# A change to a kernel

A Trainium2 kernel in raw Bass. Each change is traced through the code before it is run; then its result is given, and at the end why.

## The inputs

From the reference program:

~~~python
D_MODEL = 1024
BATCH = 1
SEQ = 128
DEPTH = 1
DEC_BATCH = 1
DEC_SEQ = 512
PAST_LEN = 128
GRID_W = 64
RMS_EPS = 1e-6
DN_HEADS = 8
DN_DK = 128
DN_DV = 128
DN_WK = DN_HEADS * DN_DK
DN_WV = DN_HEADS * DN_DV
DN_CONV = 3
DN_CHUNK = 64
NA_HEADS = 8
NA_HD = 64
NA_W = NA_HEADS * NA_HD
NA_KR = 8
NA_KC = 16
NA_QCB = 16
NA_SLAB = 32
NA_NCB = GRID_W // NA_QCB
FFN_HIDDEN = -(-8 * D_MODEL // (3 * 256)) * 256
OFF_Z = 2 * DN_WK + DN_WV
OFF_BETA = OFF_Z + DN_WV
OFF_A = OFF_BETA + 2 * DN_HEADS
OFF_NA = OFF_A + 2 * DN_HEADS
OFF_GATE = OFF_NA + 3 * NA_W
N_IN = OFF_GATE + 2 * D_MODEL
kernel_name = 'hybrid_deltanet_natten_dit_step'
_drawn_inputs = setup_inputs
def setup_inputs(seed: int = 0) -> dict:
    key = jax.random.key(seed)
    ks = jax.random.split(key, 26)
    f32 = jnp.float32
    D = D_MODEL
    def nrm(k, shape, s):
        return jax.random.normal(k, shape, f32) * s
    dt = jnp.exp(jax.random.uniform(ks[13], (DEPTH, 2, DN_HEADS), f32, math.log(1e-3), math.log(1e-1)))
    return {
        'x_prompt': nrm(ks[0], (BATCH, SEQ, D), 1.0),
        'x_sample': nrm(ks[1], (DEC_BATCH, DEC_SEQ, D), 1.0),
        'c': nrm(ks[2], (DEC_BATCH, D), 1.0),
        'cache_na_k': nrm(ks[3], (DEC_BATCH, DEPTH, PAST_LEN, NA_HEADS, NA_HD), 1.0),
        'cache_na_v': nrm(ks[4], (DEC_BATCH, DEPTH, PAST_LEN, NA_HEADS, NA_HD), 1.0),
        'state_dn': nrm(ks[5], (DEC_BATCH, DEPTH, 2, DN_HEADS, DN_DK, DN_DV), DN_DK ** -0.5),
        'c_ctx': nrm(ks[6], (D,), 1.0),
        'w_ada': nrm(ks[7], (DEPTH, D, 6 * D), 0.5 * D ** -0.5),
        'b_ada': nrm(ks[8], (DEPTH, 6 * D), 0.02),
        'norm1_g': 1.0 + nrm(ks[9], (DEPTH, D), 0.02),
        'w_in': nrm(ks[10], (DEPTH, D, N_IN), D ** -0.5),
        'dn_conv': nrm(ks[11], (DEPTH, DN_CONV, 2 * DN_WK + DN_WV), DN_CONV ** -0.5),
        'dn_a_log': jnp.log(jax.random.uniform(ks[12], (DEPTH, 2, DN_HEADS), f32, 1.0, 16.0)),
        'dn_dt_bias': dt + jnp.log(-jnp.expm1(-dt)),
        'dn_norm_g': 1.0 + nrm(ks[14], (DEPTH, DN_DV), 0.02),
        'w_pa': nrm(ks[15], (DEPTH, DN_WV, D), DN_WV ** -0.5),
        'na_qnorm_g': 1.0 + nrm(ks[16], (DEPTH, NA_HD), 0.02),
        'na_knorm_g': 1.0 + nrm(ks[17], (DEPTH, NA_HD), 0.02),
        'na_rpb': nrm(ks[18], (DEPTH, NA_HEADS, 2 * NA_KR - 1, 2 * NA_KC - 1), 0.1),
        'w_pb': nrm(ks[19], (DEPTH, NA_W, D), NA_W ** -0.5),
        'w_out': nrm(ks[20], (DEPTH, D, D), D ** -0.5),
        'norm2_g': 1.0 + nrm(ks[21], (DEPTH, D), 0.02),
        'ffn_w1': nrm(ks[22], (DEPTH, D, FFN_HIDDEN), D ** -0.5),
        'ffn_w3': nrm(ks[23], (DEPTH, D, FFN_HIDDEN), D ** -0.5),
        'ffn_w2': nrm(ks[24], (DEPTH, FFN_HIDDEN, D), FFN_HIDDEN ** -0.5),
    }
def setup_inputs(seed=0):
    import zlib
    import numpy as np
    out = dict(_drawn_inputs(seed))
    spreads = {}
    factors = {'cache_na_k': 5.32,
     'cache_na_v': 3.913,
     'state_dn': 6.653,
     'dn_norm_g': 26.873,
     'na_qnorm_g': 8.0,
     'na_knorm_g': 8.21,
     'na_rpb': 64.0,
     'norm2_g': 8.0}
    for name, (base, spread) in spreads.items():
        noise = np.random.default_rng([zlib.crc32(name.encode()), seed]).standard_normal(out[name].shape)
        drawn = base * np.exp(spread * noise) if base else spread * noise
        out[name] = jnp.asarray(drawn.astype(out[name].dtype))
    for name, factor in factors.items():
        out[name] = (out[name] * factor).astype(out[name].dtype)
    return out
~~~

## The kernel

This version passes the check below. Parts that the changes do not touch are left out, as marked.

~~~python
from contextlib import ExitStack
import numpy as np
import concourse.bass as bass
from concourse import mybir
F32 = mybir.dt.float32
ACT = mybir.ActivationFunctionType
ALU = mybir.AluOpType
AX = mybir.AxisListType
ds = bass.ds
P = 128
D = 1024
KD = D // P
CTX, LAT = 128, 512
TOK = LAT + CTX
NT = TOK // P
CT = LAT // P
EPS = 1e-6
H, DK = 8, 128
U = 2 * NT
OFF_Z = 3 * D
OFF_BETA = OFF_Z + D
OFF_NA = OFF_BETA + 4 * H
NA_H, NA_D = 8, 64
NA_W = NA_H * NA_D
OFF_GATE = OFF_NA + 3 * NA_W
FFN = 2816
KF = FFN // P
KP = NA_W // P
GRID_W, ROWS = 64, 8
KR, KC = 8, 16
# ... lines 31 to 55 left out
class Steps:
    def __init__(self, sem, names):
        self.sem, self.names, self.at = sem, names, {n: i + 1 for i, n in enumerate(names)}
        assert len(self.at) == len(names), names
        self.n, self.next = len(names), 0
    def done(self, ins, name):
        assert self.names[self.next % self.n] == name, (self.names[self.next % self.n], name)
        self.next += 1
        ins.then_inc(self.sem, 1)
    def value(self, turn, name):
        return (turn + 1) * self.n + self.at[name]
def wait_apart(e, passed, *waits):
    values = [value if isinstance(value, int) else e.to_reg(value) for _, value in waits]
    e.wait_ge(passed, 1)
    for (sem, _), value in zip(waits, values):
        e.wait_ge(sem, value)
# ... lines 72 to 82 left out
def act_steps():
    names = ["decay", "silu q", "silu k", "silu v", "square", "norm", "kq", "k rows", "L diag", "L pairs", "P5", "Y5", "P6", "Y6"]
    for s in range(NT):
        if s:
            names += [f"qs {s} {d}" for d in "fb"]
# ... lines 88 to 93 stand in the diff
    for n in (1, 2, 3, 4):
        names += [f"P{n}", f"X{n}", f"XT{n}"]
# ... lines 96 to 102 left out
UNITS = [(hh, c) for hh in range(2) for c in range(NT)]
NU = len(UNITS)
# ... lines 105 to 126 left out
def build(nc, A):
    top = ExitStack()
    with top:
        def sb(name, shape, stack=top):
            return stack.enter_context(nc.sbuf_tensor(name, shape, F32))
        def sem(name):
            return top.enter_context(nc.semaphore(name))
# ... lines 134 to 141 left out
        xT = sb("xT", [P, KD, TOK])
        hT = sb("hT", [P, KD, TOK])
        oT = sb("oT", [P, H, TOK])
# ... lines 145 to 150 stand in the diff
        w_in = A["w_in"][0].rearrange("(k p) n -> p k n", p=P)
# ... lines 152 to 157 left out
        vec_out = sem("vec_out")
# ... lines 159 to 179 left out
        strip = {k: sem(f"strip_{k}") for k in "qkvz"}
# ... lines 181 to 186 stand in the diff
        pe_dn = Steps(sem("pe_dn"), pe_steps())
# ... lines 188 to 200 stand in the diff
        nss_done = sem("nss_done")
# ... lines 202 to 207 left out
        pe_na = Steps(sem("pe_na"), pe_na_steps())
        act_na = Steps(sem("act_na"), act_na_steps())
# ... lines 210 to 219 stand in the diff
        sq2_done = sem("sq2_done")
# ... lines 221 to 227 left out
        pe_f1 = Steps(sem("pe_f1"), ["a0", "b0", "a1", "b1"])
        act_f1 = Steps(sem("act_f1"), ["a0", "a1"])
        dve_f1 = Steps(sem("dve_f1"), ["h0", "h1"])
        ld_f2 = [sem(f"ld_f2{i}") for i in range(2)]
        pe_f2 = Steps(sem("pe_f2"), ["m0", "m1", "turn 0", "turn 1"])
        dve_f2 = Steps(sem("dve_f2"), ["x0", "x1"])
        act_f2 = Steps(sem("act_f2"), ["y0", "y1"])
# ... lines 235 to 239 left out
        WA = sb("WA", [P, 4, KD, P], work)
        start = work.enter_context(ExitStack())
        xin = sb("xin", [P, NT, D], start)
        rows = sb("rows", [P, 2, P], start)
# ... lines 244 to 292 left out
        orm = sb("orm", [P, NT], dn)
# ... lines 294 to 300 stand in the diff
        nrms = sb("nrms", [P, 2, NT, NA_H], na)
        nrn = sb("nrn", [P, 2, NT, NA_H], na)
        ngain = sb("ngain", [P, 2, NA_D], na)
        ck = sb("ck", [P, NA_W], na)
        cv = sb("cv", [P, NA_W], na)
        win = sb("win", [P, CT, 3 * KC], na)
        bias = sb("bias", [P, 2, ROWS, 3 * KC], na)
# ... lines 308 to 321 left out
        na.close()
        work.close()
        late = top.enter_context(ExitStack())
        act = sb("act", [P, KF, TOK], late)
# ... lines 326 to 331 stand in the diff
        dg2 = sb("dg2", [P, NT, P], late)
        xo = sb("xo", [P, 2, TOK], late)
# ... lines 334 to 336 left out
        SEG = ((0, LAT), (LAT, CTX))
        def wide(w):
            return w[:, :, :, :].rearrange("p s k c -> p (s k c)").rearrange("p (k c) -> p k c", k=KD)
# ... lines 340 to 342 left out
        def _(e):
            e.dma_start(sq_c[:, :, :], A["squares"].rearrange("p (a b) -> p a b", a=6)).then_inc(ld_const, 16)
            e.dma_start(lv_c[:, :, :], A["levels"].rearrange("p (a b) -> p a b", b=32)).then_inc(ld_const, 16)
            e.dma_start(rows[0:48, 0, :], A["b_ada"][0].rearrange("(r c) -> r c", c=P)).then_inc(ld_vec, 16)
            e.dma_start(rows[48:56, 0, :], A["norm1_g"][0].rearrange("(r c) -> r c", c=P)).then_inc(ld_vec, 16)
            e.dma_start(rows[56:64, 0, :], A["norm2_g"][0].rearrange("(r c) -> r c", c=P)).then_inc(ld_vec, 16)
            e.dma_start(rows[64:65, 0, :], A["dn_norm_g"]).then_inc(ld_vec, 16)
            e.dma_start(rows[65:73, 0, :], A["c"][0].rearrange("(r c) -> r c", c=P)).then_inc(ld_vec, 16)
            e.dma_start(rows[73:81, 0, :], A["c_ctx"].rearrange("(r c) -> r c", c=P)).then_inc(ld_vec, 16)
            e.dma_start(rows[0:72, 1, :], A["dn_conv"][0].rearrange("t (r c) -> (t r) c", c=P)).then_inc(ld_vec, 16)
            for t in range(NT):
                src = A["x_sample"][0, t * P:(t + 1) * P, :] if t < CT else A["x_prompt"][0]
# ... lines 355 to 360 left out
            with e.Fori(1, 4) as i:
                for s in range(4):
                    if s % 2 == 0:
                        e.wait_ge(ada_mm, i * 2 + (s // 2 - 1))
                    e.dma_start(WA[:, s, :, :], w_ada[:, :, ds((i * 4 + s) * P, P)]).then_inc(ld_wa[s], 16)
            for kind in "qkv":
                off = "qkv".index(kind) * D
                e.dma_start(W[:, slot[kind], :, :], w_in[:, :, off:off + P]).then_inc(ld_w[kind], 16)
            def head(h, more):
                for d in range(2):
                    e.wait_ge(pe_dn.sem, pe_dn.value(h - 1, f"ks {NT - 1} b"))
                    e.wait_ge(dve_dn.sem, dve_dn.value(h - 1, f"S {NT - 2} b"))
                    e.dma_start(S[:, d, :], A["state_dn"][0, 0, d, ds(h, 1), :, :].rearrange("o k v -> k (o v)")).then_inc(ld_S, 16)
                e.wait_ge(strip["z"], h + 1)
                e.dma_start(W[:, slot["z"], :, :], w_in[:, :, ds(OFF_Z + h * P, P)]).then_inc(ld_w["z"], 16)
                if more:
                    for kind in "qkv":
                        off = "qkv".index(kind) * D
                        e.wait_ge(strip[kind], h + 1)
                        e.dma_start(W[:, slot[kind], :, :], w_in[:, :, ds(off + (h + 1) * P, P)]).then_inc(ld_w[kind], 16)
# ... lines 381 to 399 stand in the diff
            e.dma_start(rpb_dram[0:1, 32:32 + NA_H * RPB], A["na_rpb"][0].rearrange("h a b -> (h a b)").unsqueeze(0)).then_inc(rpb_pad, 16)
            e.wait_ge(rpb_pad, 48)
            shifted = rpb_dram[0:1, 31:32]
            shifted = bass.AP(shifted.tensor, shifted.offset, [[2 * KC - 1, NA_H * (2 * KR - 1)], [-1, KC], [1, 3 * KC]])
            e.dma_start(rpb_rows_dram[:, :].rearrange("c (r x) -> r c x", x=3 * KC), shifted).then_inc(rpb_rows, 16)
            e.wait_ge(dve_dn.sem, dve_dn.value(H - 1, "o out"))
# ... lines 406 to 419 stand in the diff
                    e.dma_start(bias[r * KC:(r + 1) * KC, hh, :, :], src.rearrange("c (r x) -> c r x", r=ROWS)).then_inc(ld_bias[hh], 16)
            for hh in range(2):
                bias_in(0, hh)
            e.wait_ge(proj_out, 3 * NT)
# ... lines 424 to 433 stand in the diff
            def pair(p, more):
                following = e.snap(p + 1) if more else None
                e.wait_ge(dve_na.sem, dve_na.value(p, "k rows"))
                e.dma_start(A["new_k"][0, 0].rearrange("t h d -> t (h d)")[:, ds(p * P, P)], krow_n[:, CT, :]).then_inc(st_k, 16)
                if more:
                    for hh in range(2):
                        e.wait_ge(pool_na.sem, pool_na.value(p, f"bias {hh}"))
                        bias_in(following, hh)
            with e.Fori(0, KP - 1) as p:
                pair(p, True)
# ... lines 444 to 456 stand in the diff
                e.dma_start(W[:, i, :, :], wo[:, :, (4 + i) * P:(5 + i) * P]).then_inc(ld_o[i], 16)
            f1 = [A[w][0].rearrange("(k p) n -> p k n", p=P) for w in ("ffn_w1", "ffn_w3")]
            f2 = A["ffn_w2"][0].rearrange("(k p) n -> p k n", p=P)
            def ffn_in(f, i):
                e.dma_start(W[:, i, :, :], f1[i % 2][:, :, ds((2 * f + i // 2) * P, P)]).then_inc(ld_f[i], 16)
# ... lines 462 to 486 left out
        def _(e):
# ... lines 488 to 532 left out
            def strip_mm(kind, k, h1):
                if k == 0:
                    e.wait_ge(ld_w[kind], h1 * 16)
                for b, (a, n) in enumerate(SEG):
                    m = e.matmul(ps[:, b, 0:n], W[:, slot[kind], k, :], hT[:, k, a:a + n], start=k == 0, stop=k == KD - 1, skip_group_check=True)
                if k == KD - 1:
                    m.then_inc(strip[kind], 1)
            e.wait_ge(vec_out, 1)
            for kind, before in (("q", None), ("k", "q"), ("v", "k")):
                if before:
# ... lines 543 to 563 stand in the diff
                for d in range(2):
                    e.matmul(ps[:, 2 + d, :], sq_c[:, (GT, LT)[d], :], gm[:, d * NT:d * NT + CT, :], start=True, stop=True)
# ... lines 566 to 572 stand in the diff
                wait(act_dn, "square")
                for w in range(2):
                    for t in range(NT):
                        m = e.matmul(ps[:, 7, 256 + w * NT + t:257 + w * NT + t], sqkq[:, t, w, :], sq_c[:, ONE, 0:1], start=True, stop=True, skip_group_check=True)
# ... lines 577 to 581 left out
                wait(act_dn, "silu v")
                for w in range(2):
                    for t in range(NT):
                        at = 1 + t * P + (t == CT)
                        src = kq[:, t, 0, :] if w == 0 else conv[:, 2, at:at + P]
# ... lines 587 to 607 stand in the diff
                    else:
                        wait(act_dn, "P5")
# ... lines 610 to 630 stand in the diff
                wait(pool_dn, "A")
# ... lines 632 to 660 left out
                filler(zfill, 99)
                wait(act_dn, f"v {NT - 1} f")
                for s in (0, 2):
                    for n in (s, s + 1):
# ... lines 665 to 670 stand in the diff
                    m = e.transpose(ps[:, 7, 272 + 2 * s:274 + 2 * s], arow[0:2, s * P:(s + 1) * P], sq_c[0:2, ID, 0:2])
                pe_dn.done(m, "ada")
                wait(dve_dn, "o normed")
                for t in range(NT):
                    dst = ps[:, 2, t * P:(t + 1) * P] if t < CT else ps[:, 3, 0:P]
                    m = e.transpose(dst, osum[:, t, :], IDN)
                pe_dn.done(m, "turn o")
            with e.Fori(0, H - 1) as h:
                head(h, True)
# ... lines 680 to 695 stand in the diff
            def pair(p):
                def wait(steps, name, turn=p):
                    e.wait_ge(steps.sem, steps.value(turn, name))
                def score(i):
# ... lines 700 to 702 left out
                    if i >= 2:
                        wait(dve_na, f"max {i - 2}")
# ... lines 705 to 710 left out
                wait(dve_na, "k rows")
                wait(act_na, "T lat", p - 1)
                wait(dve_na, "T ctx", p - 1)
                wait(act_na, "out", p - 1)
# ... lines 715 to 725 left out
                for i, (hh, c) in enumerate(UNITS):
# ... lines 727 to 736 left out
                    wait(act_na, f"PT {i}")
# ... lines 738 to 744 left out
            def product(bank, w, k_n, x, wait_k=None):
                for k in range(k_n):
                    if wait_k:
                        e.wait_ge(wait_k, k + 1)
                    for b, (a, n) in enumerate(SEG):
                        m = e.matmul(ps[:, bank + b, 0:n], w[:, k, :], x[:, k, a:a + n], start=k == 0, stop=k == k_n - 1, skip_group_check=True)
# ... lines 751 to 765 stand in the diff
                    e.wait_ge(ld_o[i], j * 16 + 16)
                    e.wait_ge(dve_wo.sem, dve_wo.value(j - 1, f"x{i}"))
                    pe_wo.done(product(2 * i, W[:, i, :, :], KD, yT), f"o{i}")
# ... lines 769 to 777 left out
            e.sem_inc(pe_f1.sem, 4)
# ... lines 779 to 802 left out
        def _(e):
# ... lines 804 to 834 left out
            e.activation(sp[:, 1, :, :], sp[:, 2, :, :], ACT.Ln, bias=1.0).then_inc(ba_act, 1)
# ... lines 836 to 841 left out
            for n in range(6):
                kind, d = (EG, EG, EK, EK, GL, GL)[n], n % 2
                src = ps[:, 2, n * 40:(n + 1) * 40].rearrange("p (t h) -> p t h", h=H)
                m = e.activation(pu[:, :, kind, d, :].rearrange("p h t -> p t h"), src, ACT.Exp)
            m.then_inc(prm_done, 1)
            def raw_out(kind, h1):
                j = "qkv".index(kind)
# ... lines 849 to 857 stand in the diff
                    e.wait_ge(steps.sem, steps.value(turn, name))
# ... lines 859 to 894 left out
                for q in (2, 3):
                    m = e.activation(LNTd[q * 32:q * 32 + 32, :, q * 32:q * 32 + 32], LNT[q * 32:q * 32 + 32, :, q * 32:q * 32 + 32], ACT.Copy)
                act_dn.done(m, "L diag")
                for p, c, u in ((0, 32, 0), (64, 96, 0), (32, 0, NT), (96, 64, NT)):
# ... lines 899 to 915 stand in the diff
                        for d in range(2):
# ... lines 917 to 934 left out
                e.wait_ge(strip["z"], h + 2)
# ... lines 936 to 938 left out
                wait(pe_dn, "ada rows")
                wait(pe_dn, "ada", h - 1)
# ... lines 941 to 946 left out
                act_dn.done(e.activation(orm[:, :], oss[:, :], ACT.Sqrt, bias=epsc[:, 0:1], scale=1.0 / DK), "o norm")
# ... lines 948 to 953 stand in the diff
            e.wait_ge(dve_dn.sem, dve_dn.value(H - 1, "o out"))
            e.wait_ge(pe_dn.sem, pe_dn.value(H - 1, "turn o"))
            e.wait_ge(pool_dn.sem, pool_dn.value(H - 1, "A"))
            for j in range(3):
                for t in range(NT):
                    n = j * NT + t
                    e.wait_ge(proj_mm, n + 1)
                    e.activation(qkv[:, j, t, :], ps[:, n % 4, :], ACT.Copy).then_inc(proj_out, 1)
# ... lines 962 to 966 left out
                if j < 2:
                    e.wait_ge(nss_done, NT * (j + 1))
                    e.activation(nrms[:, j, :, :], nss[:, j, :, :], ACT.Sqrt, bias=epsc[:, 0:1], scale=1.0 / NA_D).then_inc(nrms_done, 1)
# ... lines 970 to 972 left out
            def pair(p):
                def wait(steps, name, turn=p):
                    e.wait_ge(steps.sem, steps.value(turn, name))
# ... lines 976 to 981 left out
                for i in range(NU + 1):
                    if i < NU:
                        _, _, (lo, hi) = key_tiles(UNITS[i][1])
                        wait(dve_na, f"-max {i}")
# ... lines 986 to 993 left out
                wait(pe_na, f"PV {NU - 1}")
# ... lines 995 to 999 left out
            e.wait_ge(act_na.sem, act_na.value(KP - 1, "out"))
            e.wait_ge(dve_na.sem, dve_na.value(KP - 1, f"P {NU - 1}"))
            e.wait_ge(st_v, 16)
# ... lines 1003 to 1015 stand in the diff
            e.wait_ge(ss2_mm, 1)
            e.activation(ss2[:, :], ps[:, 0, 0:NT], ACT.Sqrt, bias=epsc[:, 0:1], scale=1.0 / D).then_inc(rms2_done, 1)
# ... lines 1018 to 1022 left out
            e.sem_inc(act_f1.sem, 2)
# ... lines 1024 to 1029 left out
            e.sem_inc(act_f2.sem, 2)
# ... lines 1031 to 1041 left out
        def _(e):
# ... lines 1043 to 1092 left out
            def head(h, more):
                def wait(steps, name, turn=h):
                    e.wait_ge(steps.sem, steps.value(turn, name))
                def done(m, name):
                    dve_dn.done(m, name)
# ... lines 1098 to 1210 left out
                wait(act_dn, "silu z")
                oh = oT[:, ds(h, 1), :].rearrange("p o c -> p (o c)")
                e.scalar_tensor_tensor(oT[:, ds(h, 1), 0:LAT].rearrange("p o c -> p (o c)"), ps[:, 2, :], cols[:, DNG:DNG + 1], zs[:, 0:LAT], ALU.mult, ALU.mult)
                done(e.scalar_tensor_tensor(oT[:, ds(h, 1), LAT:TOK].rearrange("p o c -> p (o c)"), ps[:, 3, 0:CTX], cols[:, DNG:DNG + 1], zs[:, LAT:TOK], ALU.mult, ALU.mult), "o out")
# ... lines 1215 to 1224 stand in the diff
                    e.wait_ge(nsq_done, n + 1)
                    e.tensor_reduce(nss[:, j, t, :], nsq[:, n % 2, :].rearrange("p (h d) -> p h d", d=NA_D), AX.X, ALU.add).then_inc(nss_done, 1)
# ... lines 1227 to 1234 left out
            e.tensor_scalar(ngain[:, 0, :], ngain[:, 0, :], float(NA_D) ** -0.5, None, ALU.mult).then_inc(ngain_done, 1)
            e.wait_ge(ngain_done, 1)
            e.wait_ge(nrow_done, 2)
            e.sem_inc(dve_na.sem, dve_na.n)
            e.sem_inc(st_k, 16)
            def pair(p):
                def wait(steps, name, turn=p):
                    e.wait_ge(steps.sem, steps.value(turn, name))
                wait(pe_na, "turn", p - 1)
                for j, rows_ in enumerate((qrow, krow_n)):
# ... lines 1245 to 1248 left out
                    src = qkv[:, j, :, ds(p * P, P)].rearrange("p t (h d) -> p t h d", d=NA_D)
# ... lines 1250 to 1254 left out
                for i in range(NU + 1):
                    if i < NU:
                        hh, c = UNITS[i]
                        _, _, (lo, hi) = key_tiles(c)
                        wait_apart(e, ngain_done, (pe_na.sem, pe_na.value(p, f"score {i}")), (pool_na.sem, pool_na.value(p, f"bias {hh}")))
                        add = bm[:, hh, c if c < CT else 0, lo:hi]
                        m = e.tensor_tensor_reduce(Sx[:, i % 2, lo:hi], ps[:, i % 2, lo:hi], add, 1.0, -3.0e38, ALU.add, ALU.max, mx[:, i:i + 1])
                        dve_na.done(m, f"max {i}")
                        wait(dve_na, f"max {i}")
                        dve_na.done(e.tensor_scalar(nmx[:, i:i + 1], mx[:, i:i + 1], -1.0, None, ALU.mult), f"-max {i}")
                    if i:
                        _, _, (lo, hi) = key_tiles(UNITS[i - 1][1])
                        wait(act_na, f"exp {i - 1}")
                        dve_na.done(e.reciprocal(rs[:, i - 1:i], sm[:, i - 1:i]), f"1/sum {i - 1}")
                        wait(dve_na, f"1/sum {i - 1}")
# ... lines 1270 to 1273 left out
            e.tensor_tensor(mods[:, 16:48, :], mods[:, 16:48, :], cols[:, B_ADA + 16:B_ADA + 48].unsqueeze(2).to_broadcast([P, 32, 2]), ALU.add).then_inc(mods_done, 1)
            e.wait_ge(mods_done, 1)
            e.scalar_tensor_tensor(gain2[:, :, :], mods[:, 32:40, :], 1.0, cols[:, N2:N2 + 8].unsqueeze(2).to_broadcast([P, KD, 2]), ALU.add, ALU.mult).then_inc(mods_done, 1)
# ... lines 1277 to 1291 stand in the diff
                    e.wait_ge(pe_wo.sem, pe_wo.value(j, f"o{i}"))
                    for b, (a, n) in enumerate(SEG):
                        x = xT[:, ds(j * 4 + i, 1), a:a + n].rearrange("p o c -> p (o c)")
                        gate = mods[:, ds(j * 4 + i + 16, 1), b]
# ... lines 1296 to 1300 left out
            e.tensor_tensor(dg2[:, :, :], IDN.unsqueeze(1).to_broadcast([P, NT, P]), rn2[:, :].unsqueeze(2).to_broadcast([P, NT, P]), ALU.mult).then_inc(dg2_done, 1)
            e.wait_ge(rstd2_mm, 1)
            e.wait_ge(dve_wo.sem, dve_wo.value(1, "x3"))
            for k in range(KD):
                e.tensor_tensor(hT[:, k, 0:LAT], xT[:, k, 0:LAT], ps[:, 6, :], ALU.mult)
                e.tensor_tensor(hT[:, k, LAT:TOK], xT[:, k, LAT:TOK], ps[:, 7, 0:CTX], ALU.mult).then_inc(xn2_done, 1)
            e.sem_inc(dve_f1.sem, 2)
# ... lines 1308 to 1316 left out
            with e.Fori(0, KD // 2) as n:
                for i in range(2):
                    e.wait_ge(pe_f2.sem, pe_f2.value(n, f"m{i}"))
                    e.wait_ge(pe_f2.sem, pe_f2.value(n - 1, f"turn {i}"))
                    for b, (a, w) in enumerate(SEG):
                        x = xT[:, ds(2 * n + i, 1), a:a + w].rearrange("p o c -> p (o c)")
                        gate = mods[:, ds(2 * n + i + 40, 1), b]
# ... lines 1324 to 1333 left out
                def wait(steps, name, turn=h):
                    e.wait_ge(steps.sem, steps.value(turn, name))
# ... lines 1336 to 1354 left out
            e.wait_ge(act_dn.sem, act_dn.value(H - 1, "ada"))
# ... lines 1356 to 1382 left out
def kernel(**inputs):
# ... lines 1384 to 1388 left out
    A = {n: nc.dram_tensor("in_" + n, a.shape, mybir.dt.from_np(a.dtype), kind="ExternalInput").ap() for n, a in arrays.items()}
    for name, shape in _OUTS:
        A[name] = nc.dram_tensor("out_" + name, shape, F32, kind="ExternalOutput").ap()
# ... lines 1392 to 1394 left out
~~~

## The check

Each version is built for the chip and then run in the instruction-level simulator with its race detector on. The run must end, and the outputs must be finite and agree with the reference within bounds. A version can fail by a data race, a semaphore race, a deadlock, NaN or inf, wrong values, a read of memory that it has not written, or a refusal by the build. The simulator fills memory that was never written with NaN and refuses most reads of bytes that still belong to an earlier tile.

## Change 1, to the kernel above

~~~diff
--- before.py
+++ after.py
@@ -88,6 +88,8 @@
         names += [f"v {s} {d}" for d in "fb"]
         names += [f"state {d}" for d in "fb"] if not s else []
     return names + ["silu z", "ada rows", "o square", "o norm", "ada"]
+NE = 4
+assert NE * (H - 1) * P == 3 * NA_W + 2 * D
 def dve_steps():
     names = ["prm", "taps", "conv q", "conv k", "conv v", "1/norm", "beta", "-beta", "v rows", "kv ctx", "L", "L diag"]
     names += ["P0", "X0", "XT0"]
@@ -145,6 +147,8 @@
         naT = sb("naT", [P, KP, TOK])
         W = sb("W", [P, 4, KD, P])
         ps = top.enter_context(nc.psum_tensor("ps", [P, 8, 512], F32))
+        WE = naT[:, 2:4, :].rearrange("p a c -> p (a c)")[:, 0:D].rearrange("p (k c) -> p k c", k=KD)
+        stage = naT[:, 0:2, :]
         IDN = sq_c[:, ID, :]
         ONES = sq_c[:, ONE, :]
         B_ADA, N1, N2, DNG, CONV = 0, 48, 56, 64, 65
@@ -181,6 +185,11 @@
         raw = {k: sem(f"raw_{k}") for k in "qkv"}
         conv_part = sem("conv_part")
         bk_part = sem("bk_part")
+        ld_e = sem("ld_e")
+        strip_e = sem("strip_e")
+        e_out = sem("e_out")
+        st_e = [sem(f"st_e{i}") for i in range(2)]
+        ext_dram = nc.dram_tensor("ext_dram", (NE * (H - 1), P, TOK), F32)
         ld_S = sem("ld_S")
         st_S = sem("st_S")
         slot = {"q": 0, "k": 1, "v": 2, "z": 3}
@@ -188,13 +197,12 @@
         act_dn = Steps(sem("act_dn"), act_steps())
         dve_dn = Steps(sem("dve_dn"), dve_steps())
         pool_dn = Steps(sem("pool_dn"), POOL_STEPS)
-        ld_nw = [sem(f"ld_nw{j}") for j in range(3)]
+        ld_fq = [sem(f"ld_fq{j}") for j in range(3)]
         ld_nc = sem("ld_nc")
         rpb_pad = sem("rpb_pad")
         rpb_rows = sem("rpb_rows")
         ld_bias = [sem(f"ld_bias{hh}") for hh in range(2)]
         zrow_done = sem("zrow_done")
-        hg_done = sem("hg_done")
         proj_mm = sem("proj_mm")
         proj_out = sem("proj_out")
         nsq_done = sem("nsq_done")
@@ -210,10 +218,11 @@
         dve_na = Steps(sem("dve_na"), dve_na_steps())
         pool_na = Steps(sem("pool_na"), ["bias 0", "bias 1"])
         ld_m = [sem(f"ld_m{i}") for i in range(4)]
+        ld_g = [sem(f"ld_g{i}") for i in range(2)]
         mods_done = sem("mods_done")
-        pe_mg = Steps(sem("pe_mg"), ["gA", "gB", "pA", "pB"])
-        act_mg = Steps(sem("act_mg"), ["gA", "gB"])
-        dve_mg = Steps(sem("dve_mg"), ["yA", "yB", "y"])
+        pe_mg = Steps(sem("pe_mg"), ["pA0", "pB0", "pA1", "pB1"])
+        act_mg = Steps(sem("act_mg"), ["g0", "g1"])
+        dve_mg = Steps(sem("dve_mg"), ["yA0", "yB0", "y0", "yA1", "yB1", "y1"])
         ld_o = [sem(f"ld_o{i}") for i in range(4)]
         pe_wo = Steps(sem("pe_wo"), [f"o{i}" for i in range(4)])
         dve_wo = Steps(sem("dve_wo"), [f"x{i}" for i in range(4)])
@@ -294,7 +303,9 @@
         orn = sb("orn", [P, NT], dn)
         dn.close()
         na = work.enter_context(ExitStack())
-        hG = sb("hG", [P, KD, CT, P], na)
+        fq = WA[:, :, :, :].rearrange("p s k c -> p (s k c)")[:, 0:KP * TOK].rearrange("p (s c) -> p s c", s=KP)
+        fk = W[:, :, :, :].rearrange("p s k c -> p (s k c)")[:, 0:KP * TOK].rearrange("p (s c) -> p s c", s=KP)
+        fv = sb("fv", [P, KP, TOK], na)
         qkv = sb("qkv", [P, 3, NT, NA_W], na)
         nsq = sb("nsq", [P, 2, NA_W], na)
         nss = sb("nss", [P, 2, NT, NA_H], na)
@@ -326,6 +337,9 @@
         yT = act[:, 0:KD, :]
         sg = sb("sg", [P, 2, TOK], late)
         pr = sb("pr", [P, 2, TOK], late)
+        gates = act[:, KD:KD + 4, :].rearrange("p (i g) c -> p i g c", i=2)
+        sgm = act[:, KD + 4:KD + 8, :].rearrange("p (i g) c -> p i g c", i=2)
+        prod = act[:, KD + 8:KD + 12, :].rearrange("p (i g) c -> p i g c", i=2)
         W2 = sb("W2", [P, 2, KF, P], late)
         ss2 = sb("ss2", [P, NT], late)
         rn2 = sb("rn2", [P, NT], late)
@@ -381,19 +395,32 @@
                 for s in range(4):
                     e.wait_ge(pe_dn.sem, pe_dn.value(h - 1, "ada rows"))
                     e.dma_start(WA[:, s, :, :], w_ada[:, :, ds((16 + h * 4 + s) * P, P)]).then_inc(ld_wa[s], 16)
+                def extra_in(j):
+                    e.wait_ge(strip_e, h * NE + (j + 1))
+                    e.dma_start(WE, w_in[:, :, ds(OFF_NA + (h * NE + j) * P, P)]).then_inc(ld_e, 16)
+                def extra_store(j):
+                    e.wait_ge(e_out, h * NE + (j + 1))
+                    e.dma_start(ext_dram[ds(h * NE + j, 1), :, :].rearrange("o p c -> p (o c)"), stage[:, j % 2, :]).then_inc(st_e[j % 2], 16)
+                if more:
+                    extra_in(0)
+                    for j in (1, 2, 3):
+                        extra_in(j)
+                        extra_store(j - 1)
                 for d in range(2):
                     e.wait_ge(act_dn.sem, act_dn.value(h, f"state {'fb'[d]}"))
                     e.dma_start(A["new_state"][0, 0, d, ds(h, 1), :, :].rearrange("o k v -> k (o v)"), Sc[:, d, :]).then_inc(st_S, 16)
+                if more:
+                    extra_store(3)
             e.wait_ge(ada_mm, 9)
             with e.Fori(0, H - 1) as h:
                 head(h, True)
             head(H - 1, False)
+            for i in range(2):
+                e.wait_ge(st_e[i], 16 * NE // 2 * (H - 1) + 16)
+            e.dma_start(fk, ext_dram[KP:2 * KP, :, :].rearrange("s p c -> p s c")).then_inc(ld_fq[1], 16)
+            e.wait_ge(pe_dn.sem, pe_dn.value(H - 1, "ada rows"))
+            e.dma_start(fq, ext_dram[0:KP, :, :].rearrange("s p c -> p s c")).then_inc(ld_fq[0], 16)
             e.wait_ge(st_S, 16 * 2 * H + 32)
-            na_w = w_in[:, :, OFF_NA:OFF_NA + 3 * NA_W]
-            e.wait_ge(pe_dn.sem, pe_dn.value(H - 1, "ada rows"))
-            e.dma_start(wide(WA), na_w[:, :, 0:NA_W]).then_inc(ld_nw[0], 16)
-            e.wait_ge(strip["z"], H + 1)
-            e.dma_start(wide(W), na_w[:, :, NA_W:2 * NA_W]).then_inc(ld_nw[1], 16)
             e.wait_ge(zrow_done, 1)
             e.dma_start(rpb_dram[0:1, 0:32], zrow[:, :]).then_inc(rpb_pad, 16)
             e.dma_start(rpb_dram[0:1, 32 + NA_H * RPB:], zrow[:, :]).then_inc(rpb_pad, 16)
@@ -406,14 +433,13 @@
             e.wait_ge(act_dn.sem, act_dn.value(H - 1, "ada"))
             e.wait_ge(pe_dn.sem, pe_dn.value(H - 1, "turn o"))
             e.wait_ge(pool_dn.sem, pool_dn.value(H - 1, "A"))
+            e.dma_start(fv[:, :, :], ext_dram[2 * KP:3 * KP, :, :].rearrange("s p c -> p s c")).then_inc(ld_fq[2], 16)
             e.dma_start(ck[:, :], A["cache_na_k"][0, 0].rearrange("t h d -> t (h d)")).then_inc(ld_nc, 16)
             e.dma_start(cv[:, :], A["cache_na_v"][0, 0].rearrange("t h d -> t (h d)")).then_inc(ld_nc, 16)
             e.dma_start(win[:, :, :], A["window"].rearrange("p (c x) -> p c x", c=CT)).then_inc(ld_nc, 16)
             e.dma_start(ngain[:, 0, :], A["na_qnorm_g"].partition_broadcast(P).rearrange("p o d -> p (o d)")).then_inc(ld_nc, 16)
             e.dma_start(ngain[:, 1, :], A["na_knorm_g"].partition_broadcast(P).rearrange("p o d -> p (o d)")).then_inc(ld_nc, 16)
             e.wait_ge(rpb_rows, 16)
-            e.wait_ge(proj_mm, NT)
-            e.dma_start(wide(WA), na_w[:, :, 2 * NA_W:3 * NA_W]).then_inc(ld_nw[2], 16)
             def bias_in(p, hh):
                 for r in range(ROWS):
                     src = rpb_rows_dram[:, ds(((2 * p + hh) * (2 * KR - 1) + KR - 1 - r) * 3 * KC, ROWS * 3 * KC)]
@@ -424,10 +450,10 @@
             e.dma_start(A["new_v"][0, 0].rearrange("t h d -> t (h d)"), qkv[:, 2, CT, :]).then_inc(st_v, 16)
             pa_w = A["w_pa"][0].rearrange("(k p) n -> p k n", p=P)
             pb_w = A["w_pb"][0].rearrange("(k p) n -> p k n", p=P)
-            merge_w = ((w_in, OFF_GATE, KD), (w_in, OFF_GATE + D, KD), (pa_w, 0, KD), (pb_w, 0, KP))
-            def merge_in(n, i):
-                w, off, k = merge_w[i]
-                e.dma_start(W[:, i, 0:k, :], w[:, :, ds(off + n * P, P)]).then_inc(ld_m[i], 16)
+            merge_w = ((pa_w, KD), (pb_w, KP)) * 2
+            def merge_in(f, i):
+                w, k = merge_w[i]
+                e.dma_start(W[:, i, 0:k, :], w[:, :, ds((2 * f + i // 2) * P, P)]).then_inc(ld_m[i], 16)
             e.wait_ge(proj_mm, 2 * NT)
             for i in range(4):
                 merge_in(0, i)
@@ -444,13 +470,25 @@
             pair(KP - 1, False)
             e.wait_ge(st_k, 16 * KP + 16)
             e.wait_ge(st_v, 16)
-            with e.Fori(1, KD) as n:
-                for i, name in enumerate(pe_mg.names):
-                    wait_apart(e, zrow_done, (pe_mg.sem, pe_mg.value(n - 1, name)))
-                    merge_in(n, i)
+            def gates_in(f, i):
+                for g in range(2):
+                    src = ext_dram[ds(3 * KP + g * KD + 2 * f + i, 1), :, :].rearrange("o p c -> p (o c)")
+                    e.dma_start(gates[:, i, g, :], src).then_inc(ld_g[i], 16)
+            e.wait_ge(act_na.sem, act_na.value(KP - 1, "out"))
+            e.wait_ge(dve_na.sem, dve_na.value(KP - 1, f"P {NU - 1}"))
+            e.wait_ge(pool_na.sem, pool_na.value(KP - 1, "bias 1"))
+            for i in range(2):
+                gates_in(0, i)
+            with e.Fori(1, KD // 2) as f:
+                for i in range(2):
+                    for n in (2 * i, 2 * i + 1):
+                        wait_apart(e, zrow_done, (pe_mg.sem, pe_mg.value(f - 1, pe_mg.names[n])))
+                        merge_in(f, n)
+                    wait_apart(e, zrow_done, (act_mg.sem, act_mg.value(f - 1, f"g{i}")))
+                    gates_in(f, i)
             wo = A["w_out"][0].rearrange("(k p) n -> p k n", p=P)
             for i, name in enumerate(pe_mg.names):
-                e.wait_ge(pe_mg.sem, pe_mg.value(KD - 1, name))
+                e.wait_ge(pe_mg.sem, pe_mg.value(KD // 2 - 1, name))
                 e.dma_start(W[:, i, :, :], wo[:, :, i * P:(i + 1) * P]).then_inc(ld_o[i], 16)
             for i in range(4):
                 e.wait_ge(pe_wo.sem, pe_wo.value(0, f"o{i}"))
@@ -543,21 +581,36 @@
                     e.wait_ge(raw[before], 1)
                 for k in range(KD):
                     strip_mm(kind, k, 1)
+            e.sem_inc(strip_e, 1)
             e.sem_inc(pe_dn.sem, pe_dn.n)
             def head(h, more):
                 def wait(steps, name, turn=h):
                     e.wait_ge(steps.sem, steps.value(turn, name))
-                fill = [("k", k) for k in range(KD)] + [("v", k) for k in range(KD)] if more else []
+                fill = [(kind, k) for kind in ("k", 1, "v", 2) for k in range(KD)] if more else []
                 zfill = [("z", k) for k in range(KD)]
                 def filler(queue, n=1):
                     for _ in range(min(n, len(queue))):
                         kind, k = queue.pop(0)
                         if k == 0:
                             if kind == "z" and not more:
-                                wait(act_dn, "silu z", h - 1)
+                                e.wait_ge(e_out, h * NE + 1)
+                            elif kind == "v":
+                                e.wait_ge(e_out, h * NE + 2)
+                            elif kind in ("k", "z"):
+                                e.wait_ge(e_out, h * NE + (1 if kind == "k" else 3))
                             else:
-                                e.wait_ge(raw[{"k": "q", "v": "k", "z": "v"}[kind]], h + 2)
-                        strip_mm(kind, k, h + 1 if kind == "z" else h + 2)
+                                e.wait_ge(raw[{1: "k", 2: "v"}[kind]], h + 2)
+                        if kind in (1, 2):
+                            extra_mm(kind, k)
+                        else:
+                            strip_mm(kind, k, h + 1 if kind == "z" else h + 2)
+                def extra_mm(j, k):
+                    if k == 0:
+                        e.wait_ge(ld_e, h * (16 * NE) + 16 * (j + 1))
+                    for b, (a, n) in enumerate(SEG):
+                        m = e.matmul(ps[:, b, 0:n], WE[:, k, :], hT[:, k, a:a + n], start=k == 0, stop=k == KD - 1, skip_group_check=True)
+                    if k == KD - 1:
+                        m.then_inc(strip_e, 1)
                 wait(pool_dn, "g mask")
                 wait(dve_dn, "o out", h - 1)
                 wait(act_dn, "ada", h - 1)
@@ -566,7 +619,7 @@
                     m = e.matmul(ps[:, 4, d * P:(d + 1) * P], sq_c[:, (GT, LT)[d], :], gm[:, d * NT + CT, :], start=True, stop=True, skip_group_check=True)
                 pe_dn.done(m, "dt")
                 if more:
-                    wait(act_dn, "silu z", h - 1)
+                    e.wait_ge(e_out, h * NE + 1)
                     e.wait_ge(raw["v"], h + 1)
                     for k in range(KD):
                         strip_mm("q", k, h + 2)
@@ -587,21 +640,24 @@
                         dst = ps[:, 2 + w, t * P:(t + 1) * P] if t < CT else ps[:, 4, w * P:(w + 1) * P]
                         m = e.transpose(dst, src, IDN)
                 pe_dn.done(m, "turn k v")
-                filler(fill, 3)
+                if more:
+                    e.wait_ge(raw["q"], h + 2)
+                    for k in range(KD):
+                        extra_mm(0, k)
                 wait(act_dn, "L diag")
                 wait(dve_dn, "L diag")
                 for u in range(U):
                     m = e.matmul(ps[:, 5, u * 32:(u + 1) * 32], LNTd[:, u, :], lv_c[:, 2 * len(LEVELS), :], start=True, stop=True, skip_group_check=True)
                 pe_dn.done(m, "P0")
                 for n in range(1, 6):
-                    filler(fill)
+                    filler(fill, (3, 2, 3)[(2 * n - 2) % 3])
                     wait(dve_dn, f"X{n - 1}")
                     if n == 5:
                         wait(act_dn, "L pairs")
                     for u in range(U):
                         m = e.matmul(ps[:, 5, u * 32:(u + 1) * 32], (LNTd if n < 5 else LNTp)[:, u, :], Xc[:, u, :], start=True, stop=True, skip_group_check=True)
                     pe_dn.done(m, f"P{n}")
-                    filler(fill)
+                    filler(fill, (3, 2, 3)[(2 * n - 1) % 3])
                     wait(dve_dn, f"XT{n - 1}")
                     if n < 5:
                         wait(dve_dn, f"P{n}")
@@ -610,21 +666,20 @@
                     for u in range(U):
                         m = e.matmul(ps[:, 6, u * 32:(u + 1) * 32], XTd[:, u, :], Pc[:, u, :], start=True, stop=True, skip_group_check=True)
                     pe_dn.done(m, f"Y{n}")
-                filler(fill)
+                filler(fill, 2)
                 wait_apart(e, vec_out, (act_dn.sem, act_dn.value(h, "Y5")), (dve_dn.sem, dve_dn.value(h, "Y5")))
                 for u in range(U):
                     lo, hi, d = (0, 64, 0) if u < NT else (64, 0, 1)
                     c = (u % NT) * 64
                     m = e.matmul(ps[hi:hi + 64, 5 + d, c:c + 64], LNT[lo:lo + 64, u, hi:hi + 64], X64[lo:lo + 64, u, :], start=True, stop=True, skip_group_check=True)
                 pe_dn.done(m, "P6")
-                filler(fill)
+                filler(fill, 3)
                 wait_apart(e, vec_out, (act_dn.sem, act_dn.value(h, "P6")), (dve_dn.sem, dve_dn.value(h, "P6")))
                 for u in range(U):
                     lo, hi, d = (0, 64, 0) if u < NT else (64, 0, 1)
                     c = (u % NT) * 64
                     m = e.matmul(ps[lo:lo + 64, 2 + d, c:c + 64], P6c[hi:hi + 64, u, :], XT[hi:hi + 64, u, hi:hi + 64], start=True, stop=True, skip_group_check=True)
                 pe_dn.done(m, "Y6")
-                filler(fill, 99)
                 wait(act_dn, "Y6")
                 wait(dve_dn, "Y6")
                 wait(pool_dn, "kd")
@@ -665,6 +720,10 @@
                         e.wait_ge(ld_wa[n], h * 16 + 80)
                     m = ada_rows(ps[0:2, 4, s * P:(s + 2) * P], s)
                 pe_dn.done(m, "ada rows")
+                if more:
+                    wait(act_dn, "silu z")
+                    for k in range(KD):
+                        extra_mm(3, k)
                 wait(act_dn, "ada rows")
                 wait(dve_dn, f"o {NT - 1} b")
                 for s in range(4):
@@ -680,16 +739,14 @@
             head(H - 1, False)
             e.wait_ge(act_dn.sem, act_dn.value(H - 1, "ada"))
             e.wait_ge(dve_dn.sem, dve_dn.value(H - 1, "o out"))
-            e.wait_ge(hg_done, 1)
             for j in range(3):
-                e.wait_ge(ld_nw[j], 16)
+                e.wait_ge(ld_fq[j], 16)
                 for t in range(NT):
                     n = j * NT + t
                     if n >= 4:
                         e.wait_ge(proj_out, n - 3)
-                    for k in range(KD):
-                        tokens = hG[:, k, t, :] if t < CT else hT[:, k, LAT:TOK]
-                        m = e.matmul(ps[:, n % 4, :], tokens, wide((WA, W, WA)[j])[:, k, :], start=k == 0, stop=k == KD - 1)
+                    for s in range(KP):
+                        m = e.transpose(ps[:, n % 4, s * P:(s + 1) * P], (fq, fk, fv)[j][:, s, t * P:(t + 1) * P], IDN)
                     m.then_inc(proj_mm, 1)
             e.wait_ge(proj_out, 3 * NT)
             e.sem_inc(pe_na.sem, pe_na.n)
@@ -751,15 +808,13 @@
                 return m
             e.wait_ge(act_na.sem, act_na.value(KP - 1, "out"))
             e.sem_inc(pe_mg.sem, pe_mg.n)
-            with e.Fori(0, KD) as n:
-                for i, (name, x, k_n) in enumerate((("gA", hT, KD), ("gB", hT, KD), ("pA", oT, KD), ("pB", naT, KP))):
-                    e.wait_ge(ld_m[i], n * 16 + 16)
-                    if i < 2:
-                        e.wait_ge(act_mg.sem, act_mg.value(n - 1, name))
-                    else:
-                        e.wait_ge(dve_mg.sem, dve_mg.value(n - 1, ("yA", "yB")[i - 2]))
+            with e.Fori(0, KD // 2) as f:
+                for i, name in enumerate(pe_mg.names):
+                    e.wait_ge(ld_m[i], f * 16 + 16)
+                    e.wait_ge(dve_mg.sem, dve_mg.value(f - 1, "y" + name[1:]))
+                    x, k_n = ((oT, KD), (naT, KP))[i % 2]
                     pe_mg.done(product(2 * i, W[:, i, :, :], k_n, x), name)
-            e.wait_ge(dve_mg.sem, dve_mg.value(KD - 1, "y"))
+            e.wait_ge(dve_mg.sem, dve_mg.value(KD // 2 - 1, "y1"))
             e.sem_inc(pe_wo.sem, 4)
             with e.Fori(0, 2) as j:
                 for i in range(4):
@@ -849,9 +904,17 @@
                 e.wait_ge(strip[kind], h1)
                 e.activation(raws[:, j, 1:1 + LAT], ps[:, 0, :], ACT.Copy)
                 e.activation(raws[:, j, 2 + LAT:2 + TOK], ps[:, 1, 0:CTX], ACT.Copy).then_inc(raw[kind], 1)
+            def extra_out(j, h):
+                e.wait_ge(strip_e, h * NE + (j + 2))
+                e.wait_ge(st_e[j % 2], h * (16 * NE // 2) + 16 * (j // 2) + 16)
+                blocks = ps[:, 0, :].rearrange("p (r b c) -> p b r c", r=ROWS, c=KC)
+                e.activation(stage[:, j % 2, 0:LAT].rearrange("p (b r c) -> p b r c", b=CT, c=KC), blocks, ACT.Copy)
+                e.activation(stage[:, j % 2, LAT:TOK], ps[:, 1, 0:CTX], ACT.Copy).then_inc(e_out, 1)
             e.wait_ge(zero_done, 2)
             for kind in "qkv":
                 raw_out(kind, 1)
+            for i in range(2):
+                e.sem_inc(st_e[i], 16)
             e.sem_inc(act_dn.sem, act_dn.n)
             def head(h, more):
                 def wait(steps, name, turn=h):
@@ -899,17 +962,20 @@
                     m = e.activation(LNTp[p:p + 32, u:u + NT, c:c + 32], LNT[p:p + 32, u:u + NT, c:c + 32], ACT.Copy)
                 act_dn.done(m, "L pairs")
                 if more:
+                    extra_out(0, h)
                     raw_out("k", h + 2)
+                    extra_out(1, h)
+                    raw_out("v", h + 2)
                 wait(pe_dn, "P5")
                 act_dn.done(e.activation(Pc[:, :, :], ps[:, 5, 0:U * 32].rearrange("p (u c) -> p u c", u=U), ACT.Copy), "P5")
                 wait(pe_dn, "Y5")
                 act_dn.done(e.activation(Yc[:, :, :], ps[:, 6, 0:U * 32].rearrange("p (u c) -> p u c", u=U), ACT.Copy), "Y5")
                 wait(pe_dn, "P6")
                 act_dn.done(e.activation(P6c[64:128, 0:NT, :], ps[64:128, 5, 0:NT * 64].rearrange("p (u c) -> p u c", u=NT), ACT.Copy), "P6")
+                if more:
+                    extra_out(2, h)
                 wait(pe_dn, "Y6")
                 act_dn.done(e.activation(XT[0:64, 0:NT, 64:128], ps[0:64, 2, 0:NT * 64].rearrange("p (u c) -> p u c", u=NT), ACT.Copy), "Y6")
-                if more:
-                    raw_out("v", h + 2)
                 for s in range(NT):
                     tile = ((CT, CT), (0, 3), (1, 2), (2, 1), (3, 0))[s]
                     if s:
@@ -948,6 +1014,8 @@
                 wait(pe_dn, "ada")
                 m = e.activation(mods[:, ds(16 + h * 4, 4), :], ps[:, 7, 272:280].rearrange("p (s c) -> p s c", s=4), ACT.Copy)
                 act_dn.done(m, "ada")
+                if more:
+                    extra_out(3, h)
             with e.Fori(0, H - 1) as h:
                 head(h, True)
             head(H - 1, False)
@@ -1003,13 +1071,15 @@
             e.wait_ge(st_k, 16 * KP + 16)
             e.wait_ge(pool_na.sem, pool_na.value(KP - 1, "bias 1"))
             e.sem_inc(act_mg.sem, 2)
-            with e.Fori(0, KD) as n:
-                for i, name in enumerate(("gA", "gB")):
-                    e.wait_ge(pe_mg.sem, pe_mg.value(n, name))
-                    e.wait_ge(dve_mg.sem, dve_mg.value(n - 1, ("yA", "yB")[i]))
-                    e.activation(sg[:, i, 0:LAT], ps[:, 2 * i, :], ACT.Sigmoid)
-                    act_mg.done(e.activation(sg[:, i, LAT:TOK], ps[:, 2 * i + 1, 0:CTX], ACT.Sigmoid), name)
-            e.wait_ge(pe_mg.sem, pe_mg.value(KD - 1, "gB"))
+            with e.Fori(0, KD // 2) as f:
+                for i in range(2):
+                    e.wait_ge(ld_g[i], f * 32 + 32)
+                    e.wait_ge(dve_mg.sem, dve_mg.value(f - 1, f"yB{i}"))
+                    for g in range(2):
+                        blocks = gates[:, i, g, 0:LAT].rearrange("p (b r c) -> p r b c", b=CT, c=KC)
+                        e.activation(sgm[:, i, g, 0:LAT].rearrange("p (r b c) -> p r b c", b=CT, c=KC), blocks, ACT.Sigmoid)
+                    act_mg.done(e.activation(sgm[:, i, :, LAT:TOK], gates[:, i, :, LAT:TOK], ACT.Sigmoid), f"g{i}")
+            e.wait_ge(pe_mg.sem, pe_mg.value(KD // 2 - 1, "pB1"))
             for n in range(KD):
                 e.wait_ge(dve_wo.sem, dve_wo.value(n // 4, f"x{n % 4}"))
                 e.activation(hT[:, n, :], xT[:, n, :], ACT.Square).then_inc(sq2_done, 1)
@@ -1215,10 +1285,6 @@
             with e.Fori(0, H - 1) as h:
                 head(h, True)
             head(H - 1, False)
-            for k in range(KD):
-                blocks = hT[:, k, 0:LAT].rearrange("p (r b c) -> p b r c", r=ROWS, c=KC)
-                m = e.tensor_copy(hG[:, k, :, :].rearrange("p b (r c) -> p b r c", c=KC), blocks)
-            m.then_inc(hg_done, 1)
             for j in range(2):
                 for t in range(NT):
                     n = j * NT + t
@@ -1277,15 +1343,18 @@
             e.wait_ge(mods_done, 2)
             e.wait_ge(act_na.sem, act_na.value(KP - 1, "out"))
             e.sem_inc(dve_mg.sem, 3)
-            with e.Fori(0, KD) as n:
-                e.wait_ge(dve_mg.sem, dve_mg.value(n - 1, "y"))
-                for i, (name, gate, proj) in enumerate((("yA", "gA", "pA"), ("yB", "gB", "pB"))):
-                    e.wait_ge(act_mg.sem, act_mg.value(n, gate))
-                    e.wait_ge(pe_mg.sem, pe_mg.value(n, proj))
-                    e.tensor_tensor(pr[:, i, 0:LAT], sg[:, i, 0:LAT], ps[:, 4 + 2 * i, :], ALU.mult)
-                    dve_mg.done(e.tensor_tensor(pr[:, i, LAT:TOK], sg[:, i, LAT:TOK], ps[:, 5 + 2 * i, 0:CTX], ALU.mult), name)
-                e.wait_ge(dve_mg.sem, dve_mg.value(n, "yB"))
-                dve_mg.done(e.tensor_tensor(yT[:, ds(n, 1), :].rearrange("p o c -> p (o c)"), pr[:, 0, :], pr[:, 1, :], ALU.add), "y")
+            with e.Fori(0, KD // 2) as f:
+                for i in range(2):
+                    e.wait_ge(act_mg.sem, act_mg.value(f, f"g{i}"))
+                    e.wait_ge(dve_mg.sem, dve_mg.value(f - 1, f"y{i}"))
+                    for g, mixer in enumerate("AB"):
+                        e.wait_ge(pe_mg.sem, pe_mg.value(f, f"p{mixer}{i}"))
+                        for b, (a, n) in enumerate(SEG):
+                            m = e.tensor_tensor(prod[:, i, g, a:a + n], sgm[:, i, g, a:a + n], ps[:, 4 * i + 2 * g + b, 0:n], ALU.mult)
+                        dve_mg.done(m, f"y{mixer}{i}")
+                    e.wait_ge(dve_mg.sem, dve_mg.value(f, f"yB{i}"))
+                    y = yT[:, ds(2 * f + i, 1), :].rearrange("p o c -> p (o c)")
+                    dve_mg.done(e.tensor_tensor(y, prod[:, i, 0, :], prod[:, i, 1, :], ALU.add), f"y{i}")
             e.sem_inc(dve_wo.sem, 4)
             with e.Fori(0, 2) as j:
                 for i in range(4):
~~~

### Trace

**1. Hunks in order.**
- Constants: `NE = 4` and its assert.
- Buffers: `WE` is laid over `naT[:, 2:4, :]` and `stage` over `naT[:, 0:2, :]`.
- Semaphores `ld_e`, `strip_e`, `e_out`, `st_e[0..1]`; DRAM `ext_dram` (28, 128, 640).
- `ld_nw` becomes `ld_fq`, `hg_done` goes, `ld_g` arrives; the `mg` step lists get new names.
- `hG` is replaced by `fv`; `fq` lies over `WA`, `fk` over `W`.
- `gates`, `sgm`, `prod` lie over `act` slices 8 to 19.
- DMA queue: `extra_in`, `extra_store`, loads of `fk`, `fq`, `fv`, merge weights in pairs, `gates_in`.
- PE: `sem_inc(strip_e, 1)`, new `filler`, `extra_mm` into banks 0 and 1, a changed wait before the q strip, `extra_mm(3)` after "ada rows", transposes in place of the NA projection, four products per merge turn.
- ScalarE: `extra_out` at four places, `st_e` seeded with 16, sigmoids from `gates`.
- VectorE: `hG` copies removed, merge loop rewritten.

**2. Constants and shapes.** `NE * (H-1) * P` is 4·7·128 = 3584, and 3·512 + 2·1024 = 3584, so the assert holds. `WE` takes 1024 of the 1280 elements in two slices of 640. `fq` takes 2560 of 4096 elements. `act` has 22 slices and the highest new one is 19. `hG` was 8·4·128·4 = 16384 bytes per partition and `fv` is 4·640·4 = 10240, so space shrinks.

**3. Filler count.** `fill` has 4·8 = 32 entries. The calls inside `for n in range(1, 6)` take indices 0 to 9 of the cycle (3, 2, 3): three cycles of 8 plus 3 gives 27. The two later calls take 2 and 3, giving 32. The queue empties exactly, so dropping `filler(fill, 99)` loses nothing.

**4. `strip_e` and `ld_e`.** PE seeds `strip_e` with 1. `extra_mm` for j of head h raises it to 4h + j + 2. `extra_in(j)` waits for 4h + j + 1, which is the end of the previous user of `WE`; for h=0, j=0 this is the seed. `ld_e` reaches 64h + 16(j+1) after that load, which matches `ld_e, h * (16 * NE) + 16 * (j + 1)`. For h=3, j=2 the value is 240 on both sides. Only one `WE` load is outstanding at a time, since each is gated by a matmul that waited for the previous one. That accords with the Trainium skill's DMA page, which says only the full increment means all data landed and warns against two in-flight DMAs sharing a semaphore.

**5. `st_e`.** The seed is 16 and each head adds two stores of 16 to each of the two. `extra_out(j, h)` waits for 32h + 16(j//2) + 16: for h=0, j=2 that is 32, reached by store 0. The final wait is 16·4//2·7 + 16 = 240 = 32·7 + 16. It is reached only by all 14 stores of each parity.

**6. `e_out`: who increments it?** The one printed increment is the last line of `extra_out`: `.then_inc(e_out, 1)`. The name is new in this diff, so an unchanged omitted line cannot name it. PE seeds `strip_e`, ScalarE seeds `st_e`, and no line seeds `e_out`. After `extra_out(j, h)` it therefore stands at 4h + j + 1. At the entry of head h it stands at no more than 4h.

**7. Readers of `e_out`, one by one.**
- `extra_store(j)` waits for 4h + j + 1: exactly the copy of strip j. Consistent with no seed.
- `filler` for "k": 4h + 1, after extra 0, correct. For "v": 4h + 2, after extra 1, correct. For "z" with `more`: 4h + 3, after extra 2, correct.
- The q strip in `head`: `e.wait_ge(e_out, h * NE + 1)`. Banks 0 and 1 were last used there by extra 3 of head h−1, whose copy leaves `e_out` at 4h. This wait asks for one more.
- `filler` for "z" with `not more`: again `h * NE + 1`, which at h=7 is 29, against a total of 28.

**8. Can the q wait be met by extra 0 of the same head?** For h=0, the value needed is 1. It would come from `extra_out(0, 0)` on ScalarE, which begins with `e.wait_ge(strip_e, h * NE + (j + 2))`, that is `strip_e` ≥ 2. The seed gives 1. The next increment comes from `extra_mm(0, k)` at k=7, which stands on PE after "turn k v", well after the q strip in the same instruction stream. The TensorE page allows LDWEIGHTS to be pulled ahead of in-flight MATMULs, but matmuls keep program order, and a stream stopped at a wait does not dispatch the later group.

**9. The cycle by hand, head 0.** PE passes "dt" if its inputs arrive, then stands at `e_out` ≥ 1 with `e_out` = 0. The q strip is not issued, so `raw["q"]` cannot reach 2. `extra_mm(0)` is not issued, so `strip_e` stays at 1. ScalarE cannot complete `extra_out(0, 0)`. The DMA queue, after loading `WE` for j=0, stands in `extra_in(1)` at `strip_e` ≥ 2. None of the three can move, and no other engine touches `e_out` or `strip_e`. `raw["v"]`, the neighbouring wait, asks for 1 and is met by `raw_out(kind, 1)`; it does not help.

**10. Could an unseen seed rescue it?** A seed of 1 would have to be an added line, and every added line is printed. The loop begins at `e.Fori(0, H - 1)`, so no earlier trip supplies a count either.

**11. Does another fault come earlier?** Before the stall the new actions are the `WE` load, into `naT`, and the semaphore seeds. `naT` has no printed use that early. The `ps` accesses of head 0 up to "dt" are unchanged. `ext_dram` is not read before the head loop ends, so no unwritten bytes are reached. The new 4-D views have partition plus three dimensions, with the partition in dim 0, and ScalarE may read PSUM and write SBUF in fp32. No build refusal shows.

**12. Remaining places, briefly.** `gates_in` raises `ld_g[i]` by 32 per turn and ScalarE waits for 32f + 32. The next pair is gated on `g{i}` of the previous turn, so increments do not mix. `prod` for y{i} waits for `y{i}` of turn f−1. Merge bank pairs 0/1, 2/3, 4/5, 6/7 match `4 * i + 2 * g + b`. The transposes write 128 fp32 columns four times, one bank each. None of these is reached.

**13. Weighing.** The q-strip wait in head 0 is certain on every schedule; the matching "z" wait in head 7 would be a second stall of the same kind. The forecast is a deadlock in the first head, with PE waiting for `e_out` ≥ 1 that only work behind that wait can produce.

Verdict before the run: it deadlocks (chance of passing: 3 in 100).

### Result

The version deadlocked.

~~~text
DeadlockException: Deadlock detected!
simulate(): machine quiescent with 8 timeline(s) still parked — deadlock:
  Core 0: PE waits for ACT, ACT waits for PE.
  The program has branches, so an instruction said to be still to come may never run.
  Core 0: PE is stuck at I-1005 (EventSemaphore, just before kernel.py:575): e_out (Sem148) is 0 and must be >= 1. ACT I-2881 (Activation, kernel.py:912) would add 1, but comes 23 instructions after I-2842, where ACT is stuck; 3 more instructions would add to it.
  Core 0: ACT is stuck at I-2842 (Activation, kernel.py:905): strip_q (Sem137) is 1 and must be >= 2. PE I-1026 (Matmult, kernel.py:575) would add 1, but comes 17 instructions after I-1005, where PE is stuck.
  Core 0: SP is stuck at I-5095 (FusedRegOps, just before kernel.py:400): strip_e (Sem147) is 1 and must be >= 2. PE I-1084 (Matmult, kernel.py:611) would add 1, but comes 62 instructions after I-1005, where PE is stuck; 3 more instructions would add to it.
  Core 0: DVE is stuck at I-3764 (Reciprocal, kernel.py:1188): act_dn (Sem154) is 44 and must be >= 45. ACT I-2810 (Activation, kernel.py:927) adds 1 on each pass of its loop, and ACT is stuck in that loop at I-2842; 77 more instructions would add to it.
  Core 0: PL is stuck at I-4983 (RegisterAlu, just before kernel.py:1416): act_dn (Sem154) is 44 and must be >= 47. ACT I-2810 (Activation, kernel.py:927) adds 1 on each pass of its loop, and ACT is stuck in that loop at I-
~~~

## Trying a fix

Steps 7 to 9 found it: PE needs `e_out` (0) at 1, ACT needs `strip_q` (1) at 2, SP needs `strip_e` (1) at 2. Both `h * NE + 1` waits must lose the 1. `dve_mg`, now six steps, is also under-seeded: 5 stands where `yB0` needs 8.

~~~diff
--- before.py
+++ after.py
@@ -594,5 +594,5 @@
                         if k == 0:
                             if kind == "z" and not more:
-                                e.wait_ge(e_out, h * NE + 1)
+                                e.wait_ge(e_out, h * NE)
                             elif kind == "v":
                                 e.wait_ge(e_out, h * NE + 2)
@@ -620,5 +620,5 @@
                 pe_dn.done(m, "dt")
                 if more:
-                    e.wait_ge(e_out, h * NE + 1)
+                    e.wait_ge(e_out, h * NE)
                     e.wait_ge(raw["v"], h + 1)
                     for k in range(KD):
@@ -1343,5 +1343,5 @@
             e.wait_ge(mods_done, 2)
             e.wait_ge(act_na.sem, act_na.value(KP - 1, "out"))
-            e.sem_inc(dve_mg.sem, 3)
+            e.sem_inc(dve_mg.sem, dve_mg.n)
             with e.Fori(0, KD // 2) as f:
                 for i in range(2):
~~~

Head 0 now waits for 0, later heads for the copy of strip 3 of the head before, and head 7 for 28, the exact total. A seed of 6 puts `yB0` of turn 0 at 8 and `y1` of turn 3 at 30, as waited. The risks are a register wait for zero and a race hidden in left-out lines after the head loop, such as a buffer that moved when `fv` replaced `hG`. The counts agree everywhere printed, so passing is likely. Chance of passing: 82 in 100.

The patched version passed the check.

The pass confirms the three edits together, in the simulator and not on a chip; no run tested the `dve_mg` seed or the head 7 wait alone. The patch cures the stalls and gives up no overlap: each reuse of banks 0 and 1 still follows its copy. "Both `h * NE + 1` waits must lose the 1" is too strong: a seed of 1 would serve too, if the other waits on `e_out` rose by one.

## Why change 1 failed

A wait whose only increments lie behind it never ends; the code and the message show it. Before the change the q strip waited for "silu z" of the head before, on `act_dn`, which ScalarE seeds with `act_dn.n`.

The trace missed a second fault: `Steps.value` adds one whole list for the turn before the first, so the seed has to equal the number of names. `e.sem_inc(dve_mg.sem, 3)` was right for "yA", "yB", "y" and fell short once the change made six names. VectorE would have waited on its own count in turn 0 of the merge. No run met that stall.

The Trainium skill's page on debugging hangs lists an unsatisfiable set of semaphore waits as a cause of hangs, so a chip would hang too.

The trace in hindsight. The forecast was right, and steps 6 to 9 decided it. The second stall that step 13 expects, 29 against a total of 28 in head 7, was never reached; in the patched version that wait asks for 28. Step 12 looked at the merge waits and banks but did not check the seed of `dve_mg` against its six names. The patched version seeds `dve_mg.n`.

To carry over. When a change adds a counting semaphore or lengthens a step list, write down its seed and check every wait, first trip and last, against the seed plus the increments that can come while that wait still stands, from its own engine's earlier work or from other engines that do not depend on it; mixed bases such as 4h + 1 for both "before" and "after" strip 0 stall the first of these waits when the seed is 0, and let the second pass before its copy when the seed is 1.
